# A change to a kernel

A Trainium2 kernel in Tile. Each change is traced through the code before it is run; then its result is given, and at the end why.

## The inputs

From the reference program:

~~~python
D_MODEL = 1024
BATCH = 1
SEQ = 512
DEPTH = 2
N_MIXERS = 3
HEAD_DIM = 64
DIFF_HEADS = D_MODEL // (2 * HEAD_DIM)
ATTN_QBLOCK = 128
DIL_HEADS = D_MODEL // HEAD_DIM
DIL_PATTERNS = ((128, 1), (512, 4), (2048, 16))
DIL_QBLOCK = 64
RWKV_HEADS = D_MODEL // HEAD_DIM
DECAY_LORA = 64
AAA_LORA = 64
GATE_LORA = 128
MEM_LEN = 256
XATT_HEADS = 4
D_FF = 2816
CONV_WIDTH = 3
ALPHA = (2 * DEPTH) ** 0.25
BETA = (8 * DEPTH) ** -0.25
LN_EPS = 1e-5
GN_EPS = 64e-5
NEG_INF = -1e30
N_A = len(range(0, DEPTH, N_MIXERS))
N_B = len(range(1, DEPTH, N_MIXERS))
N_C = len(range(2, DEPTH, N_MIXERS))
kernel_name = "hybrid_diff_dilated_rwkv7_encoder"
_drawn_inputs = setup_inputs
def setup_inputs(seed: int = 0) -> dict:
    key = jax.random.key(seed)
    keys = iter(jax.random.split(key, 48))
    D, F, H, N = D_MODEL, D_FF, RWKV_HEADS, HEAD_DIM
    G = len(DIL_PATTERNS)
    inv = D ** -0.5
    def normal(shape, scale):
        return jax.random.normal(next(keys), shape, jnp.float32) * scale
    def uniform(shape, lo, hi):
        return jax.random.uniform(next(keys), shape, jnp.float32, lo, hi)
    return {
        "x": normal((BATCH, SEQ, D), 1.0),
        "mem": normal((BATCH, MEM_LEN, D), 1.0),
        "diff_w_qkv": normal((N_A, D, 3 * D), inv),
        "diff_lambda": normal((N_A, 4, HEAD_DIM), 0.1),
        "diff_subln": 1.0 + normal((N_A, 2 * HEAD_DIM), 0.02),
        "diff_w_o": normal((N_A, D, D), inv * BETA),
        "dil_w_qkv": normal((N_B, D, G * 3 * D), inv),
        "dil_w_o": normal((N_B, D, D), inv * BETA),
        "rwkv_mu": uniform((N_C, 2, 6, D), 0.0, 1.0),
        "rwkv_w_rkv": normal((N_C, 3, D, D), inv),
        "rwkv_w0": uniform((N_C, 2, D), -5.0, 0.0),
        "rwkv_w1": normal((N_C, 2, D, DECAY_LORA), inv),
        "rwkv_w2": normal((N_C, 2, DECAY_LORA, D), 0.1 * DECAY_LORA ** -0.5),
        "rwkv_a0": normal((N_C, 2, D), 0.1),
        "rwkv_a1": normal((N_C, 2, D, AAA_LORA), inv),
        "rwkv_a2": normal((N_C, 2, AAA_LORA, D), 0.1 * AAA_LORA ** -0.5),
        "rwkv_g1": normal((N_C, 2, D, GATE_LORA), inv),
        "rwkv_g2": normal((N_C, 2, GATE_LORA, D), GATE_LORA ** -0.5),
        "rwkv_k_k": 0.85 + normal((N_C, 2, D), 0.02),
        "rwkv_k_a": 1.0 + normal((N_C, 2, D), 0.02),
        "rwkv_r_k": normal((N_C, H, N), 0.1),
        "rwkv_gn_g": 1.0 + normal((N_C, D), 0.02),
        "rwkv_gn_b": normal((N_C, D), 0.02),
        "rwkv_w_o": normal((N_C, D, D), inv * BETA),
        "xatt_w_q": normal((DEPTH, D, D), inv),
        "xatt_w_kv": normal((DEPTH, D, 2 * D), inv),
        "xatt_w_o": normal((DEPTH, D, D), inv * BETA),
        "ffn_w_in": normal((DEPTH, D, 2 * F), inv),
        "ffn_conv_w": normal((DEPTH, CONV_WIDTH, F), CONV_WIDTH ** -0.5),
        "ffn_conv_b": normal((DEPTH, F), 0.02),
        "ffn_w_out": normal((DEPTH, F, D), F ** -0.5 * BETA),
        "ln_g": 1.0 + normal((DEPTH, 3, D), 0.02),
        "ln_b": normal((DEPTH, 3, D), 0.02),
    }
def setup_inputs(seed=0):
    import zlib
    import numpy as np
    out = dict(_drawn_inputs(seed))
    spreads = {}
    factors = {'diff_lambda': 8.0, 'diff_subln': 22.925, 'ffn_conv_b': 8.0}
    for name, (base, spread) in spreads.items():
        noise = np.random.default_rng([zlib.crc32(name.encode()), seed]).standard_normal(out[name].shape)
        drawn = base * np.exp(spread * noise) if base else spread * noise
        out[name] = jnp.asarray(drawn.astype(out[name].dtype))
    for name, factor in factors.items():
        out[name] = (out[name] * factor).astype(out[name].dtype)
    return out
~~~

## The kernel

This version passes the check below.

~~~python
from contextlib import ExitStack
import numpy as np
import concourse.bass as bass
import concourse.tile as tile
from concourse import mybir
from concourse._compat import with_exitstack
F32 = mybir.dt.float32
F32R = mybir.dt.float32r
AF = mybir.ActivationFunctionType
ALU = mybir.AluOpType
AX = mybir.AxisListType
D = 1024
SEQ = 512
MEM = 256
FF = 2816
NJ = FF // 128
DH = 8
LH = 16
XH = 4
ALPHA = 4.0 ** 0.25
EPS = 1e-5
NEG = -1e30
LOOK = 4
LEAD = 0.15
LEADF = 0.4
LEADX = 0.35
NORM = 6500
V1_AT = 2
NORMP = 0
TURN = 400
WARM = 8
PUMP = (0, 1, 2, 4)
def _perm(a):
    n = a.shape[-1]
    return a.reshape(32, 4, 4, n).transpose(2, 1, 0, 3).reshape(SEQ, n)
def _unperm(a):
    n = a.shape[-1]
    return a.reshape(4, 4, 32, n).transpose(2, 1, 0, 3).reshape(SEQ, n)
def _kt(a):
    k, n = a.shape
    return a.reshape(k // 128, 128, n).transpose(1, 0, 2).reshape(128, -1)
def _n_unit(w, u, half):
    return _kt(w[u * 256:(u + 1) * 256, half * 512:(half + 1) * 512])
def _nat_units(w):
    return [_n_unit(w, u, half) for half in range(2) for u in range(w.shape[0] // 256)]
def _out_units(w):
    nu = w.shape[0] // 256
    return [_n_unit(w, u, half) for u, half in _out_order(nu)]
def _out_order(nu):
    if nu > 4:
        return [(u, half) for u in range(nu) for half in range(2)]
    return [(0, 0), (1, 0), (0, 1), (1, 1), (2, 0), (2, 1), (3, 0), (3, 1)]
def _t_unit(w, c0):
    return _kt(w[:, c0:c0 + 128])
def _wall(i):
    u = []
    def cross(l):
        wq, wkv, wo = i["xatt_w_q"][l], i["xatt_w_kv"][l], i["xatt_w_o"][l]
        memT = i["mem"][0].T
        a = [_kt(memT[h * 512:(h + 1) * 512]) for h in range(2)]
        b = [_t_unit(wkv, m * 128) for m in range(8)]
        b += _nat_units(wkv[:, D:])
        b += [_t_unit(wq, m * 128) for m in range(8)]
        return a, b + _out_units(wo)
    def ffn(l):
        wi, wo = i["ffn_w_in"][l], i["ffn_w_out"][l]
        a = []
        for j in range(NJ):
            a += [_t_unit(wi, j * 128), _t_unit(wi, FF + j * 128)]
        return a + _out_units(wo)
    xT = _perm(i["x"][0]).T
    w = i["diff_w_qkv"][0]
    vu = _nat_units(w[:, 2 * D:])
    for n in range(4):
        u += [_kt(xT[n * 256:(n + 1) * 256]), vu[n]]
    for h in range(DH):
        u += [_t_unit(w, h * 128), _t_unit(w, D + h * 128)]
        if h == V1_AT:
            u += vu[4:]
    a, b = cross(0)
    o = _out_units(i["diff_w_o"][0])
    u += o + a + b + ffn(0)
    w = i["dil_w_qkv"][0]
    for p in range(LH // 2):
        for g in range(3):
            for s in range(2):
                u.append(_t_unit(w, (3 * g + s) * D + p * 128))
        v = np.concatenate([w[:, (3 * g + 2) * D + p * 128:(3 * g + 2) * D + (p + 1) * 128]
                            for g in range(3)], axis=1)
        u += [_kt(v[n * 256:(n + 1) * 256]) for n in range(4)]
    a, b = cross(1)
    o = _out_units(i["dil_w_o"][0])
    u += o + a + b + ffn(1)
    return np.concatenate([np.ascontiguousarray(a).ravel() for a in u])
def _tables():
    p = np.arange(SEQ)
    r, s, w = p // 128, (p // 32) % 4, p % 32
    t = 16 * w + 4 * s + r
    s1, w1 = s[:128], w[:128]
    dt = 16 * (w1[:, None] - w1[None]) + 4 * (s1[:, None] - s1[None])
    full = np.concatenate([-np.abs(dt - dr) for dr in range(-3, 4)], axis=1)
    dil = np.zeros((128, 4, 768), np.float32)
    uu = 4 * w1 + s1
    for q in range(4):
        d0 = np.abs(t[q * 128:(q + 1) * 128, None] - t[None])
        dil[:, q, :512] = np.where(d0 <= 64, -d0, NEG)
        d1 = np.abs(uu[:, None] - uu[None])
        dil[:, q, 512:640] = np.where(d1 <= 64, -4 * d1, NEG)
        d2 = np.abs(w1[:, None] - w1[None])
        dil[:, q, 640:] = np.where(s1[:, None] == s1[None], -16 * d2, NEG)
    return full.astype(np.float32), dil.astype(np.float32).reshape(128, -1), np.eye(128, dtype=np.float32)
@with_exitstack
def encoder(ctx: ExitStack, tc: tile.TileContext, wall, xin, lam, subln, conv, lngb, tabf, tabd, eye, out):
    nc = tc.nc
    PS = bass.MemoryType.PSUM
    const = ctx.enter_context(tc.tile_pool(name="const", bufs=1))
    acts = ctx.enter_context(tc.tile_pool(name="acts", bufs=2))
    wp = ctx.enter_context(tc.tile_pool(name="wp", bufs=6))
    st = ctx.enter_context(tc.tile_pool(name="st", bufs=4))
    dram = ctx.enter_context(tc.tile_pool(name="dram", bufs=1, space=bass.MemoryType.DRAM))
    pa = ctx.enter_context(tc.tile_pool(name="pa", bufs=2, space=PS))
    ctx.enter_context(tc.manual_schedule(engines={mybir.EngineType.PE}))
    ident = const.tile([128, 128], F32, name="ident")
    mhalf = const.tile([128, 4], F32, name="mhalf")
    nc.vector.memset(mhalf, -0.5)
    nc.scalar.copy(mhalf, mhalf)
    warm = st.tile([128, D], mybir.dt.bfloat16, name="sq", bufs=1)[:, :512]
    nc.vector.memset(warm, 0.0)
    ps = pa.tile([128, 512], F32, tag="a", name="ps_a")
    for n in range(WARM):
        nc.tensor.matmul(ps, warm[:, :128], warm, start=True, stop=True)
    state = {"off": 0, "n": 0}
    plan, queue = [], []
    look = {"n": LOOK}
    def fetch(n, parts=1, eng=nc.sync):
        raw = wp.tile([128, 1024], F32, tag="raw", name=f"raw{state['n']}", bufs=4)
        o = state["off"]
        src = wall[o:o + 128 * n].rearrange("(p n) -> p n", n=n)
        for c in range(parts):
            f = sl(c, n // parts)
            state["dma"] = eng.dma_start(raw[:, f], src[:, f])
        state["off"] = o + 128 * n
        state["n"] += 1
        return raw
    def halves():
        hi = wp.tile([128, 1024], F32R, tag="whi", name=f"whi{state['n']}")
        lo = wp.tile([128, 1024], F32R, tag="wlo", name=f"wlo{state['n']}")
        return hi, lo
    def split(n):
        raw = fetch(n)
        hi, lo = halves()
        evac(raw[:, :n], hi[:, :n], lo[:, :n])
        return hi, lo
    def expect(*items):
        plan.extend(items)
    def pump(k):
        while plan and len(queue) < k:
            if callable(plan[0]):
                if not plan[0]():
                    break
                plan.pop(0)
            else:
                queue.append(split(plan.pop(0)))
    def unit():
        pump(1 + look["n"])
        return queue.pop(0)
    def evac(ps, hi, lo, scale=None):
        if scale is None:
            nc.scalar.copy(hi, ps)
            nc.vector.tensor_tensor(lo, ps, hi.bitcast(F32), op=ALU.subtract)
        else:
            nc.scalar.mul(hi, ps, scale)
            nc.vector.scalar_tensor_tensor(lo, ps, scale, hi.bitcast(F32), op0=ALU.mult, op1=ALU.subtract)
    pe = {"now": 0.0}
    due = []
    def tick(dt):
        pe["now"] += dt
        while due and due[0][0] <= pe["now"]:
            due.pop(0)[1]()
    def flush():
        while due:
            due.pop(0)[1]()
    def mm3(ps, ah, al, bh, bl, start, stop):
        nc.tensor.matmul(ps, ah, bh, start=start, stop=False)
        nc.tensor.matmul(ps, ah, bl, start=False, stop=False)
        nc.tensor.matmul(ps, al, bh, start=False, stop=stop)
        n = 1
        for d in ps.shape[1:]:
            n *= d
        tick(max(3 * 216 * n // 512, 324))
    def bank(pool, tag):
        return pool.tile([128, 512], F32, tag=tag, name="ps_" + tag)
    def sl(k, n=128):
        return slice(k * n, k * n + n)
    def t_proj(ps, act, n=SEQ):
        xh, xl = act
        wh, wl = unit()
        for k in range(8):
            mm3(ps[:, :n], wh[:, sl(k)], wl[:, sl(k)], xh[:, k, :n], xl[:, k, :n], k == 0, k == 7)
            yield 3 * 216 * n // 512
    class Halves:
        def __init__(self, pss, act):
            self.pss, self.act = pss, act
            self.us = [unit() for _ in pss]
            self.half(0)
        def half(self, hf):
            xh, xl = self.act
            t = sl(hf, 256)
            for (wh, wl), ps in zip(self.us, self.pss):
                for k in range(8):
                    mm3(ps[:, t], wh[:, sl(k)], wl[:, sl(k)], xh[:, k, t], xl[:, k, t], k == 0, k == 7)
    def run(gen):
        for _ in gen:
            pass
    def take(gen, t):
        while t > 0:
            d = next(gen, None)
            if d is None:
                break
            t -= d
    def weave(main, fills, lead):
        cur, spent = 0, 0.0
        for pos in main:
            while cur < min(int(pos), len(fills)):
                run(fills[cur][0])
                cur, spent = cur + 1, 0.0
            while cur < len(fills):
                gen, total = fills[cur][:2]
                goal = (pos + (fills[cur] + (lead,))[2] - cur) * total
                d = 0
                while spent < goal and d is not None:
                    d = next(gen, None)
                    spent += d or 0
                if d is not None:
                    break
                cur, spent = cur + 1, 0.0
        for fill in fills[cur:]:
            run(fill[0])
    def new_act(name):
        h = acts.tile([128, 8, 512], F32R, tag="ah", name=name + "h")
        l = acts.tile([128, 8, 512], F32R, tag="al", name=name + "l")
        return h, l
    def places(where):
        if not callable(where):
            return lambda n: bank(*where)
        two = []
        def at(n):
            if not two:
                two.extend(where())
            return two[n]
        return at
    class OutNorm:
        def __init__(self, ln, nk, ktile):
            self.ln, self.nk, self.ktile = ln, nk, ktile
            self.acc, self.us, self.done = {}, {}, set()
            self.order = _out_order(nk // 2)
        def part(self, u, q, hf):
            wh, wl = self.us[u, hf]
            for j in range(2):
                k = 2 * u + j
                ah, al = self.ktile(k)
                t, w = sl(q), sl(j, 512)
                mm3(self.acc[q][hf], ah[:, t], al[:, t], wh[:, w], wl[:, w], k == 0, k == self.nk - 1)
                yield 648
            self.done.add((u, q, hf))
        def load(self, u, hf):
            while (u, hf) not in self.us:
                self.us[self.order.pop(0)] = unit()
        def early(self, q, banks):
            self.acc[q] = banks()
            for u, hf in _out_order(4)[:6]:
                self.load(u, hf)
                yield from self.part(u, q, hf)
        def finish(self, banks, first, res, last, turns, lead_in, rows=None):
            ln, nu = self.ln, self.nk // 2
            with ExitStack() as c:
                if rows is None:
                    tp = c.enter_context(tc.tile_pool(name=f"tail{ln}", bufs=1, reuse_waits="tile"))
                    rows = lambda n: tp.tile([128, D], F32, name=f"row{n}")
                gb = [rows(n) for n in range(2)]
                for n in range(2):
                    nc.scalar.dma_start(gb[n], bass.AP(lngb.tensor, lngb.offset + (ln * 2 + n) * D,
                                                       [[0, 128], [1, D]]))
                xs = [rows(2 + q) for q in range(4)]
                tmp = rows(6)
                for q in range(4):
                    nc.scalar.dma_start(xs[q], res[sl(q), :])
                ynext, act = None, None
                if not last:
                    ynext = dram.tile([SEQ, D], F32, name=f"y{ln}")
                    act = new_act(f"x{ln}")
                def left(u, q, hf):
                    if (u, q, hf) not in self.done:
                        run(self.part(u, q, hf))
                look["n"] = 0
                for us, qs in first:
                    for u in us:
                        self.load(*u)
                    for q in qs:
                        if q not in self.acc:
                            self.acc[q] = banks(q)
                    for u in us:
                        for q in qs:
                            left(u[0], q, u[1])
                ready = 0.0
                for q in range(4):
                    for n, hf in ((q, 0), (1, 0), (q, 1)) if q == 0 else ((q, 0), (q, 1)):
                        for u in range(nu):
                            self.load(u, hf)
                            left(u, n, hf)
                    with tc.high_priority(offset=NORMP):
                        self.norm(q, xs[q], gb, out if last else ynext, tmp)
                    pump(PUMP[q])
                    if not last:
                        ready = max(ready, pe["now"]) + NORM
                        for n in range(2):
                            due.append((ready + 700 * n,
                                        lambda q=q, n=n, x=xs[q], where=places(turns(q)):
                                        self.turn(q, n, x, act, where(n))))
                look["n"] = LOOK
                led = lead_in(act)
                flush()
                return act, ynext, led
        def norm(self, q, xs, gb, dst, tmp):
            sm = st.tile([128, 6], F32, name="sm6", tag="sm6")
            for hf in range(2):
                f = sl(hf, 512)
                nc.vector.scalar_tensor_tensor(xs[:, f], xs[:, f], ALPHA, self.acc[q][hf],
                                               op0=ALU.mult, op1=ALU.add, accum_out=sm[:, hf:hf + 1])
            nmu, ss, ve, rs = (sm[:, n:n + 1] for n in range(2, 6))
            nc.vector.tensor_scalar(nmu, sm[:, 0:1], sm[:, 1:2], -1.0 / D, op0=ALU.add, op1=ALU.mult)
            sq = st.tile([128, D], mybir.dt.bfloat16, name="sq", bufs=1)
            nc.scalar.activation(sq, xs, AF.Square, bias=nmu, accum_out=ss)
            for n in range(2):
                f = sl(n, 512)
                nc.vector.scalar_tensor_tensor(tmp[:, f], xs[:, f], nmu, gb[0][:, f], op0=ALU.add, op1=ALU.mult)
            nc.vector.tensor_scalar(ve, ss, 1.0 / D, EPS, op0=ALU.mult, op1=ALU.add)
            nc.gpsimd.tensor_tensor(rs, ve, mhalf[:, 0:1], op=ALU.pow)
            for n in range(2):
                f = sl(n, 512)
                nc.vector.scalar_tensor_tensor(xs[:, f], tmp[:, f], rs, gb[1][:, f], op0=ALU.mult, op1=ALU.add)
                nc.scalar.dma_start(dst[sl(q), f], xs[:, f])
        def turn(self, q, n, xs, act, ps):
            tps = ps.rearrange("p (a b) -> p a b", b=128)
            for k in range(4):
                nc.tensor.transpose(tps[:, k, :], xs[:, sl(n * 4 + k)], ident)
            pe["now"] += 440
            d = (slice(None), sl(n, 4), sl(q))
            with tc.high_priority(offset=TURN):
                evac(tps, act[0][d], act[1][d])
    def mem_load(mt):
        if mt is None:
            return False
        for n in range(2):
            raw = fetch(1024)
            f = sl(n, 4)
            evac(raw, mt[0][:, f, :].rearrange("p a b -> p (a b)"), mt[1][:, f, :].rearrange("p a b -> p (a b)"))
        return True
    def mem_keys(mt, kv, ms):
        for m in ms:
            ps = bank(pa, "a")
            run(t_proj(ps, mt, MEM))
            evac(ps[:, :MEM], kv[0][:, m, :], kv[1][:, m, :])
    def mem_values(mt, kv, pz):
        mh, ml = mt
        for hf in range(2):
            pss = [bank(pz, "o") for q in range(2)]
            for u in range(4):
                wh, wl = unit()
                for q in range(2):
                    for j in range(2):
                        k = 2 * u + j
                        w = sl(j, 512)
                        mm3(pss[q], mh[:, k, sl(q)], ml[:, k, sl(q)], wh[:, w], wl[:, w], k == 0, k == 7)
            for q in range(2):
                evac(pss[q], kv[2][:, q, sl(hf, 512)], kv[3][:, q, sl(hf, 512)])
    def stack_q(ps, q0, q1, s0, s1):
        a, b = slice(0, 64), slice(64, 128)
        nc.scalar.mul(q0[a, :], ps[a, :], s0)
        nc.scalar.mul(q1[b, :], ps[b, :], s1)
        nc.vector.scalar_tensor_tensor(q0[b, :], ps[a, :], s0, q0[a, :].bitcast(F32), op0=ALU.mult, op1=ALU.subtract)
        nc.vector.scalar_tensor_tensor(q1[a, :], ps[b, :], s1, q1[b, :].bitcast(F32), op0=ALU.mult, op1=ALU.subtract)
    def stack_k(ps, k0, k1, kl):
        a, b = slice(0, 64), slice(64, 128)
        nc.scalar.copy(k0[a, :], ps[a, :])
        nc.scalar.copy(k1[b, :], ps[b, :])
        nc.vector.tensor_tensor(kl[a, :], ps[a, :], k0[a, :].bitcast(F32), op=ALU.subtract)
        nc.vector.tensor_tensor(kl[b, :], ps[b, :], k1[b, :].bitcast(F32), op=ALU.subtract)
        nc.scalar.copy(k0[b, :], ps[a, :])
        nc.scalar.copy(k1[a, :], ps[b, :])
    def stacked_scores(S, c, t, qs, ks, kl):
        h = sl(c, 64)
        nc.tensor.matmul(S, qs[c][:, t], ks[c], start=True, stop=False)
        nc.tensor.matmul(S, qs[c][h, t], kl[h, :], start=False, stop=True)
    def diff_attention(act, oT, pz, vp, ap, on_):
        V = vp.tile([128, 4, D], F32, name="V")
        tab = vp.tile([128, 896], F32, name="tabf")
        sub = vp.tile([128, 128], F32, name="sub")
        lm = vp.tile([128, 4, 64], F32, name="lm")
        lp = vp.tile([128, 2, 64], F32, name="lp")
        ls = vp.tile([128, 4], F32, name="ls")
        nlam = vp.tile([128, 1], F32, name="nlam")
        def vproj0():
            pss = [bank(pa, "a") if q < 2 else bank(pz, "o") for q in range(4)]
            xh, xl = act
            for u in range(4):
                n = 1 if u else 2
                raws = fetch(1024, n), fetch(1024, n, nc.sync if u else nc.scalar)
                wh, wl = halves()
                for c in range(n):
                    f, w = slice(2 * u + c, 2 * u + 2 if c or n == 1 else 2 * u + 1), sl(c, 1024 // n)
                    evac(raws[0][:, w], xh[:, f, :].rearrange("p a b -> p (a b)"),
                         xl[:, f, :].rearrange("p a b -> p (a b)"))
                    evac(raws[1][:, w], wh[:, w], wl[:, w])
                for j in range(2):
                    k = 2 * u + j
                    w = sl(j, 512)
                    for q in range(4):
                        mm3(pss[q], xh[:, k, sl(q)], xl[:, k, sl(q)], wh[:, w], wl[:, w], k == 0, k == 7)
            for q in range(4):
                (nc.scalar.copy if q % 2 else nc.vector.tensor_copy)(V[:, q, 0:512], pss[q])
        def vproj1():
            us = [unit() for _ in range(4)]
            for q in range(4):
                ps = bank(pa, "a")
                for k in range(8):
                    wh, wl = us[k // 2]
                    w = sl(k % 2, 512)
                    mm3(ps, act[0][:, k, sl(q)], act[1][:, k, sl(q)], wh[:, w], wl[:, w], k == 0, k == 7)
                    yield 648
                (nc.scalar.copy if q % 2 else nc.vector.tensor_copy)(V[:, q, 512:1024], ps)
        qk = {}
        def proj(h):
            sc = 0.125 * 2.0 ** (h + 1)
            ps = bank(pa, "a")
            yield from t_proj(ps, act)
            q = [ap.tile([128, 512], F32R, tag=f"q{c}", name="q") for c in range(2)]
            stack_q(ps, q[0], q[1], sc, sc)
            ps = bank(pa, "a")
            yield from t_proj(ps, act)
            k = [ap.tile([128, 512], F32R, tag=f"k{c}", name="k") for c in range(3)]
            stack_k(ps, *k)
            qk[h] = q, k[:2], k[2]
            if h == V1_AT:
                yield from vproj1()
        def scores(h, q):
            slope = 2.0 ** -(h + 1)
            es = []
            sm = st.tile([128, 2], F32, name="sm")
            for c in range(2):
                S = bank(pz, "s")
                stacked_scores(S, c, sl(q), *qk[h])
                u = ap.tile([128, 512], F32, tag=f"u{c}", name="u")
                m = st.tile([128, 1], F32, tag=f"m{c}", name="m")
                nc.vector.tensor_tensor_reduce(out=u, in0=S, in1=tab[:, (3 - q) * 128:(7 - q) * 128],
                                               scale=-slope, scalar=3.0e38, op0=ALU.add, op1=ALU.min, accum_out=m)
                nc.scalar.activation(u, u, AF.Exp, bias=m, scale=-1.0, accum_out=sm[:, c:c + 1])
                es.append(u)
            rc = st.tile([128, 2], F32, name="rc")
            nc.vector.reciprocal(rc, sm)
            nc.vector.tensor_scalar_mul(rc[:, 1:2], rc[:, 1:2], nlam)
            nc.vector.tensor_scalar_mul(es[0], es[0], rc[:, 0:1])
            nc.vector.scalar_tensor_tensor(es[0], es[1], rc[:, 1:2], es[0], op0=ALU.mult, op1=ALU.add)
            return es[0]
        def turn(p):
            tp = bank(pz, "t").rearrange("p (a b) -> p a b", b=128)
            for k in range(4):
                nc.tensor.transpose(tp[:, k, :], p[:, sl(k)], ident)
            PT = ap.tile([128, 4, 128], F32, tag="PT", name="PT")
            nc.scalar.copy(PT, tp)
            return PT
        def values(h, q, PT, on):
            o = bank(pz, "o")[:, :128]
            for k in range(4):
                nc.tensor.matmul(o, PT[:, k, :], V[:, k, sl(h)], start=k == 0, stop=k == 3)
            sq = ap.tile([128, 128], F32, tag="sq", name="sq")
            ss = st.tile([128, 2], F32, name="ss")
            nc.scalar.activation(sq, o, AF.Square, accum_out=ss[:, 0:1])
            nc.vector.tensor_scalar(ss[:, 1:2], ss[:, 0:1], 1.0 / 128, EPS, op0=ALU.mult, op1=ALU.add)
            rr = st.tile([128, 1], F32, name="rr")
            nc.gpsimd.tensor_tensor(rr, ss[:, 1:2], mhalf[:, 0:1], op=ALU.pow)
            nc.vector.scalar_tensor_tensor(on[:, q, :], o, rr, sub, op0=ALU.mult, op1=ALU.mult)
        def close(h, on):
            tp = bank(pz, "t")
            for q in range(4):
                nc.tensor.transpose(tp[:, sl(q)], on[:, q, :], ident)
            evac(tp, oT[0][:, h, :], oT[1][:, h, :])
        late = on_.early(1, lambda: [bank(pz, "s") for _ in range(2)])
        def main():
            n = 4 * DH
            P, PT, on = {}, {}, {}
            for i in range(n + 3):
                seg = min(i // 4, DH - 1)
                base = (i - 4 * seg) / (4.0 if seg < DH - 1 else 6.0)
                step = 1.0 / 12 if seg < DH - 1 else 1.0 / 18
                yield seg + base
                if i < n:
                    P[i] = scores(i // 4, i % 4)
                else:
                    take(late, 2000)
                yield seg + base + step
                if 0 <= i - 1 < n:
                    PT[i - 1] = turn(P.pop(i - 1))
                yield seg + base + 2 * step
                j = i - 2
                if 0 <= j < n:
                    if j % 4 == 0:
                        on[j // 4] = ap.tile([128, 4, 128], F32, tag="on", name="on")
                    values(j // 4, j % 4, PT.pop(j), on[j // 4])
                j = i - 3
                if 0 <= j < n and j % 4 == 3:
                    close(j // 4, on.pop(j // 4))
        vproj0()
        with tc.issue_after(state["dma"].ins):
            nc.sync.dma_start(tab, tabf)
            nc.sync.dma_start(ident, eye)
            nc.sync.dma_start(sub, bass.AP(subln.tensor, subln.offset, [[0, 128], [1, 128]]))
            nc.sync.dma_start(lm, bass.AP(lam.tensor, lam.offset, [[0, 128], [64, 4], [1, 64]]))
        nc.vector.tensor_scalar_mul(sub, sub, 0.8)
        nc.vector.tensor_tensor(lp[:, 0, :], lm[:, 0, :], lm[:, 1, :], op=ALU.mult)
        nc.vector.tensor_tensor(lp[:, 1, :], lm[:, 2, :], lm[:, 3, :], op=ALU.mult)
        nc.vector.reduce_sum(ls[:, 0:2], lp, axis=AX.X)
        nc.scalar.activation(ls[:, 2:4], ls[:, 0:2], AF.Exp)
        nc.vector.scalar_tensor_tensor(nlam, ls[:, 3:4], -0.2, ls[:, 2:3], op0=ALU.add, op1=ALU.subtract)
        run(proj(0))
        weave(main(), [(proj(h + 1), 10368 * (3 if h + 1 == V1_AT else 1)) for h in range(DH - 1)]
              + [(on_.early(0, lambda: [bank(pa, "a") for _ in range(2)]), 7776)], LEADF)
        run(late)
    def dil_attention(act, oT, pools, vp, ap, on_, led):
        tab = vp.tile([128, 4, 768], F32, name="tabd")
        nc.scalar.dma_start(tab.rearrange("p a b -> p (a b)"), tabd)
        NP = LH // 2
        qkv = {}
        def place(p, g, s, ps):
            sc = [0.125 * 2.0 ** ((2 * p + c + 1) / 2.0) for c in range(2)]
            if g == 0 and s == 0:
                q = [ap.tile([128, 512], F32R, tag=f"q{c}", name="q") for c in range(2)]
                stack_q(ps, q[0], q[1], sc[0], sc[1])
                return q
            if g == 0:
                k = [ap.tile([128, 512], F32R, tag=f"k{c}", name="k") for c in range(3)]
                stack_k(ps, *k)
                return k
            f = ap.tile([128, 512], F32, tag=f"f{g}{s}", name="f")
            if s == 0:
                for c in range(2):
                    nc.scalar.mul(f[sl(c, 64), :], ps[sl(c, 64), :], sc[c])
            else:
                nc.vector.tensor_copy(f, ps)
            return f
        led.half(1)
        led = [place(0, n // 2, n % 2, ps) for n, ps in enumerate(led.pss)]
        psS, pt = pools()
        def proj(p):
            r = led if p == 0 else []
            for n in range(len(r), 6):
                ps = bank(pa, "a")
                yield from t_proj(ps, act)
                r.append(place(p, n // 2, n % 2, ps))
            us = [unit() for _ in range(4)]
            V = ap.tile([128, 4, 384], F32, tag="V", name="V")
            for q in range(4):
                ps = bank(pa, "a")[:, :384]
                for k in range(8):
                    wh, wl = us[k // 2]
                    w = sl(k % 2, 384)
                    mm3(ps, act[0][:, k, sl(q)], act[1][:, k, sl(q)], wh[:, w], wl[:, w], k == 0, k == 7)
                    yield 486
                (nc.scalar.copy if q % 2 else nc.vector.tensor_copy)(V[:, q, :], ps)
            qkv[p] = r, V
        def scores(p, q, c):
            (q0, k0, q1, k1, q2, k2), V = qkv[p]
            t, b = sl(q), sl(c, 64)
            S = psS.tile([128, 1024], F32, tag="s", name="S")
            stacked_scores(S[:, :512], c, t, q0, k0[:2], k0[2])
            nc.tensor.matmul(S[:, 512:640], q1[b, t], k1[b, t], start=True, stop=True)
            nc.tensor.matmul(S[:, 640:768], q2[b, t], k2[b, t], start=True, stop=True)
            u = ap.tile([128, 768], F32, tag="u", name="u", bufs=2)
            m = st.tile([128, 1], F32, tag="m", name="m")
            slope = 2.0 ** (-(2 * p + c + 1) / 2.0)
            nc.vector.tensor_tensor_reduce(out=u, in0=S[:, :768], in1=tab[:, q, :], scale=-slope,
                                           scalar=3.0e38, op0=ALU.add, op1=ALU.min, accum_out=m)
            sm = st.tile([128, 2], F32, name="sm")
            nc.scalar.activation(u, u, AF.Exp, bias=m, scale=-1.0, accum_out=sm[:, 0:1])
            nc.vector.reciprocal(sm[:, 1:2], sm[:, 0:1])
            nc.vector.tensor_scalar_mul(u, u, sm[:, 1:2])
            return u
        def turn(u, PT, n):
            tp = bank(pt, "t")[:, :384].rearrange("p (a b) -> p a b", b=128)
            for k in range(3):
                nc.tensor.transpose(tp[:, k, :], u[:, sl(3 * n + k)], ident)
            (nc.vector.tensor_copy if n else nc.scalar.copy)(PT[:, sl(n, 3), :], tp)
        def values(p, q, PTs):
            V = qkv[p][1]
            o = bank(pt, "t")[:, :128]
            for n in range(6):
                for c in range(2):
                    vt = n if n < 4 else q
                    vc = (0 if n < 4 else n - 3) * 128 + c * 64
                    nc.tensor.matmul(o[sl(c, 64), :], V[:, vt, vc:vc + 64], PTs[c][:, n, :],
                                     start=n == 0, stop=n == 5)
            evac(o, oT[0][:, p, sl(q)], oT[1][:, p, sl(q)])
        def two_banks():
            ps = psS.tile([128, 1024], F32, tag="s", name="S")
            return ps[:, :512], ps[:, 512:]
        late = on_.early(1, two_banks)
        def main():
            n = 8 * NP
            us, PTs = {}, {}
            for i in range(n + 2):
                pos = min(i / 8.0, NP - 1 + (i - 8 * (NP - 1)) / 10.0)
                step = 1 / 8.0 if pos < NP - 1 else 1 / 10.0
                yield pos
                j = i - 2
                if j >= 0:
                    PTs[j] = ap.tile([128, 6, 128], F32, tag="PT", name="PT", bufs=3)
                    for h in range(2):
                        turn(us[j], PTs[j], h)
                        yield pos + 0.2 * step * (h + 1)
                if i < n:
                    us[i] = scores(i // 8, i // 2 % 4, i % 2)
                else:
                    take(late, 2600)
                yield pos + 0.7 * step
                if j >= 0 and j % 2 == 1:
                    values(j // 8, j // 2 % 4, [PTs.pop(j - 1), PTs.pop(j)])
        run(proj(0))
        weave(main(), [(proj(p + 1), 46656) for p in range(NP - 1)]
              + [(on_.early(0, lambda: [bank(pa, "a") for _ in range(2)]), 7776)], LEAD)
        run(late)
        return two_banks, pt
    def cross_attention(act, kv, oT, pz, ap, on_):
        kh, kl, vh, vl = kv
        qs = {}
        def proj(h):
            qh = ap.tile([128, 2, 512], F32R, tag="xqh", name="xqh")
            ql = ap.tile([128, 2, 512], F32R, tag="xql", name="xql")
            for n in range(2):
                ps = bank(pa, "a")
                yield from t_proj(ps, act)
                evac(ps, qh[:, n, :], ql[:, n, :], 0.0625)
            qs[h] = qh, ql
        def scores(h, q):
            qh, ql = qs[h]
            t = sl(q)
            S = bank(pz, "s")[:, :MEM]
            for e in range(2):
                m = 2 * h + e
                mm3(S, qh[:, e, t], ql[:, e, t], kh[:, m, :], kl[:, m, :], e == 0, e == 1)
            mx = st.tile([128, 1], F32, tag="m", name="mx")
            nc.vector.reduce_max(mx, S, axis=AX.X, negate=True)
            e_ = ap.tile([128, MEM], F32, tag="e", name="e", bufs=4)
            sm = st.tile([128, 2], F32, name="sm")
            nc.scalar.activation(e_, S, AF.Exp, bias=mx, scale=1.0, accum_out=sm[:, 0:1])
            nc.vector.reciprocal(sm[:, 1:2], sm[:, 0:1])
            nc.vector.tensor_scalar_mul(e_, e_, sm[:, 1:2])
            return e_
        def values(h, PT):
            for e in range(2):
                o = bank(pz, "o")
                for k in range(2):
                    cc = slice(h * 256 + e * 128, h * 256 + e * 128 + 128)
                    mm3(o, vh[:, k, cc], vl[:, k, cc], PT[0][:, k, :], PT[1][:, k, :], k == 0, k == 1)
                evac(o, oT[0][:, 2 * h + e, :], oT[1][:, 2 * h + e, :])
        late = on_.early(1, lambda: [bank(pz, "s") for _ in range(2)])
        def main():
            n = 4 * XH
            es, tp, PT = {}, None, {}
            for i in range(n + 3):
                seg = min(i // 4, XH - 1)
                base = (i - 4 * seg) / (4.0 if seg < XH - 1 else 6.0)
                step = 1.0 / 8 if seg < XH - 1 else 1.0 / 12
                yield seg + base
                if i < n:
                    es[i] = scores(i // 4, i % 4)
                else:
                    take(late, 2000)
                yield seg + base + step
                j = i - 1
                if 0 <= j < n:
                    h, q = j // 4, j % 4
                    if q == 0:
                        PT[h] = [ap.tile([128, 2, 512], F32R, tag="PT" + x, name="PT" + x) for x in "hl"]
                    if q % 2 == 0:
                        tp = bank(pz, "t").rearrange("p (a b) -> p a b", b=256)
                    e_ = es.pop(j)
                    for k in range(2):
                        nc.tensor.transpose(tp[:, k, sl(q % 2)], e_[:, sl(k)], ident)
                    if q % 2 == 1:
                        f = sl(q // 2, 256)
                        evac(tp, PT[h][0][:, :, f], PT[h][1][:, :, f])
                j = i - 2
                if 0 <= j < n and j % 4 == 3:
                    values(j // 4, PT.pop(j // 4))
        run(proj(0))
        weave(main(), [(proj(h + 1), 10368) for h in range(XH - 1)]
              + [(on_.early(0, lambda: [bank(pa, "a") for _ in range(2)]), 7000, 0.4)], LEADX)
        run(late)
    def ffn(l, act, pz, hs, led):
        with ExitStack() as c:
            gp = c.enter_context(tc.tile_pool(name=f"gp{l}", bufs=2, reuse_waits="tile"))
            cw = gp.tile([128, NJ, 4], F32, name="cw", bufs=1)
            nc.scalar.dma_start(cw, conv[l])
            def tail(j, pg, pv):
                g = gp.tile([128, 512], F32, tag="g", name="g")
                nc.scalar.activation(g, pg, AF.Identity, bias=cw[:, j, 3:4], scale=cw[:, j, 1:2])
                for w, dst, src in ((2, (0, 384), 128), (2, (384, 480), 32), (2, (480, 511), 1),
                                    (0, (128, 512), 0), (0, (32, 128), 384), (0, (1, 32), 480)):
                    n = dst[1] - dst[0]
                    d = g[:, dst[0]:dst[1]]
                    nc.vector.scalar_tensor_tensor(d, pg[:, src:src + n], cw[:, j, w:w + 1], d,
                                                   op0=ALU.mult, op1=ALU.add)
                nc.scalar.activation(g, g, AF.Gelu)
                h = gp.tile([128, 512], F32, tag="h", name="h")
                nc.vector.tensor_tensor(h, g, pv, op=ALU.mult)
                hi, lo = hs(j)
                nc.scalar.copy(hi, h)
                nc.vector.tensor_tensor(lo, h, hi.bitcast(F32), op=ALU.subtract)
            led.half(1)
            pss = led.pss
            tail(0, pss[0], pss[1])
            tail(1, pss[2], pss[3])
            for j in range(2, NJ):
                pg, pv = bank(pa, "a"), bank(pz, "o")
                run(t_proj(pg, act))
                run(t_proj(pv, act))
                tail(j, pg, pv)
    def others(name):
        return tc.tile_pool(name=name, bufs=2, space=PS, reuse_waits="tile")
    act = new_act("x")
    res = xin
    mems = [{}, {}]
    U = [1024] * 8
    for l in range(2):
        if l == 0:
            expect(*U, *U, *([1024] * 4))
        else:
            for p in range(LH // 2):
                expect(*([1024] * 6 + [768] * 4))
        expect(*U, lambda m=mems[l]: mem_load(m.get("mt")))
        expect(*U, *U, *U, *U, *([1024] * (3 * NJ)))
    for l in range(2):
        mt_kv = mems[l]
        oT = new_act(f"o{l}")
        o_ = oT
        on = OutNorm(3 * l, 8, lambda k, o_=o_: (o_[0][:, k, :], o_[1][:, k, :]))
        with ExitStack() as cz:
            c2, c3 = ExitStack(), ExitStack()
            def memory():
                kvp = c2.enter_context(tc.tile_pool(name=f"kv{l}", bufs=1, reuse_waits="tile"))
                kv = [kvp.tile([128, 8, MEM] if n < 2 else [128, 2, D], F32R, name=f"kv{n}") for n in range(4)]
                mp = c3.enter_context(tc.tile_pool(name=f"mp{l}", bufs=1, reuse_waits="tile"))
                mt_kv["mt"] = [mp.tile([128, 8, MEM], F32R, name="m" + x) for x in "hl"]
                return kv
            if l == 0:
                pz = cz.enter_context(others("pz0"))
                with ExitStack() as c:
                    vp = c.enter_context(tc.tile_pool(name="vp0", bufs=1, reuse_waits="tile"))
                    ap = c.enter_context(tc.tile_pool(name="ap0", bufs=2, reuse_waits="tile"))
                    diff_attention(act, oT, pz, vp, ap, on)
                kv = memory()
                act, res, _ = on.finish(lambda q: [bank(pz, "t" if q == 2 else "o") for _ in range(2)],
                                        [(((0, 0), (1, 0)), (2, 3))], res, False,
                                        lambda q: (pa, "a") if q == 0 else (pz, "s"),
                                        lambda a: mem_keys(mt_kv["mt"], kv, range(3)))
            else:
                with ExitStack() as cp:
                    def pools():
                        cpz.close()
                        return cp.enter_context(others("psS")), cp.enter_context(others("pt"))
                    with ExitStack() as c:
                        vp = c.enter_context(tc.tile_pool(name="vp1", bufs=1, reuse_waits="tile"))
                        ap = c.enter_context(tc.tile_pool(name="ap1", bufs=2, reuse_waits="tile"))
                        two, pt = dil_attention(act, oT, pools, vp, ap, on, led)
                    kv = memory()
                    act, res, _ = on.finish(lambda q: two() if q == 2 else [bank(pt, "t") for _ in range(2)],
                                            [(((0, 0), (1, 0)), (2, 3))], res, False,
                                            lambda q: two if q else (pa, "a"),
                                            lambda a: mem_keys(mt_kv["mt"], kv, range(3)))
                pz = cz.enter_context(others("pz1"))
            with c3:
                mem_keys(mt_kv["mt"], kv, range(3, 8))
                mem_values(mt_kv["mt"], kv, pz)
            oT = new_act(f"c{l}")
            o2 = oT
            on = OutNorm(3 * l + 1, 8, lambda k, o_=o2: (o_[0][:, k, :], o_[1][:, k, :]))
            with ExitStack() as c:
                ap = c.enter_context(tc.tile_pool(name=f"xa{l}", bufs=2, reuse_waits="tile"))
                cross_attention(act, kv, oT, pz, ap, on)
            act, res, led = on.finish(lambda q: [bank(pz, "t" if q == 2 else "o") for _ in range(2)],
                                      [(((0, 0), (1, 0)), (2, 3))], res, False,
                                      lambda q: (pa, "a") if q == 0 else (pz, "s"),
                                      lambda a: Halves([bank(pa, "a"), bank(pz, "o"), bank(pa, "a"), bank(pz, "o")], a))
            c2.close()
            with ExitStack() as c:
                fp = c.enter_context(tc.tile_pool(name=f"ff{l}", bufs=1, reuse_waits="tile"))
                f8 = new_act(f"f{l}")
                g8 = [fp.tile([128, 2, 512], F32R, tag=f"g{n}", name="g") for n in range(NJ - 8)]
                def hs(j, f8=f8, g8=g8):
                    return tuple(x[:, j, :] for x in f8) if j < 8 else (g8[j - 8][:, 0, :], g8[j - 8][:, 1, :])
                ffn(l, act, pz, hs, led)
                where = [(pa, "a"), (pz, "s"), (pz, "t"), (pz, "o")]
                first = [(us, qs) for us in [((0, 0), (0, 1), (1, 0), (1, 1))] for qs in ((1, 2), (0, 3))]
                first += [(((u, 0), (u, 1)), (1, 2, 0, 3)) for u in range(2, 8)]
                act, res, led = OutNorm(3 * l + 2, NJ, hs).finish(
                    lambda q: [bank(*where[q]) for _ in range(2)], first, res, l == 1,
                    lambda q: where[q] if q < 2 else (pz, "s"),
                    lambda a: Halves([bank(pa, "a"), bank(pa, "a"), bank(pz, "t"), bank(pz, "t")], a) if a else None,
                    lambda n: fp.tile([128, D], F32, tag=f"g{n}", name="row"))
            if l == 0:
                cpz = cz.pop_all()
def kernel(**inputs):
    import concourse.bacc as _bacc
    import concourse.tile as _tile
    from concourse import mybir as _mybir
    from concourse.bass_utils import run_bass_kernel_spmd as _run
    i = {k: np.asarray(v) for k, v in inputs.items()}
    tabf, tabd, eye = _tables()
    cw = np.concatenate([i["ffn_conv_w"], i["ffn_conv_b"][:, None]], axis=1)
    ins = {
        "wall": _wall(i),
        "x": _perm(i["x"][0]),
        "lam": i["diff_lambda"][0],
        "subln": i["diff_subln"],
        "conv": cw.reshape(2, 4, NJ, 128).transpose(0, 3, 2, 1),
        "lngb": np.stack([i["ln_g"].reshape(6, D), i["ln_b"].reshape(6, D)], axis=1),
        "tabf": tabf,
        "tabd": tabd,
        "eye": eye,
    }
    nc = _bacc.Bacc("TRN2", target_bir_lowering=False, num_devices=1)
    arrays, args = {}, []
    for name, a in ins.items():
        a = np.ascontiguousarray(a)
        arrays[f"in_{name}_dram"] = a
        args.append(nc.dram_tensor(f"in_{name}_dram", a.shape, _mybir.dt.from_np(a.dtype), kind="ExternalInput").ap())
    args.append(nc.dram_tensor("out_0_dram", (SEQ, D), F32, kind="ExternalOutput").ap())
    with _tile.TileContext(nc) as tc:
        encoder(tc, *args)
    r = _run(nc, [arrays], core_ids=[0])
    return np.ascontiguousarray(_unperm(r.results[0]["out_0_dram"])).reshape(1, SEQ, D)
~~~

## The check

Each version is built for the chip and then run in the instruction-level simulator with its race detector on. The run must end, and the outputs must be finite and agree with the reference within bounds. A version can fail by a data race, a semaphore race, a deadlock, NaN or inf, wrong values, a read of memory that it has not written, or a refusal by the build. The simulator fills memory that was never written with NaN and refuses most reads of bytes that still belong to an earlier tile. Tile gives a tile its slot at its first write; tiles of one tag take their slots in the order in which the code first writes them, while other ready work may be reordered; a deadlock over slots is found when the kernel is built.

## Change 1, to the kernel above

~~~diff
--- before.py
+++ after.py
@@ -24,8 +24,12 @@
 LEAD = 0.15
 LEADF = 0.4
 LEADX = 0.35
-NORM = 6500
+NORM = 7000
 V1_AT = 2
+S1, S2, S3 = 0.25, 0.5, 0.75
+LAG = 2
+UB = 3
+KEYS = 400
 NORMP = 0
 TURN = 400
 WARM = 8
@@ -360,7 +364,8 @@
         for m in ms:
             ps = bank(pa, "a")
             run(t_proj(ps, mt, MEM))
-            evac(ps[:, :MEM], kv[0][:, m, :], kv[1][:, m, :])
+            with tc.high_priority(offset=KEYS):
+                evac(ps[:, :MEM], kv[0][:, m, :], kv[1][:, m, :])
     def mem_values(mt, kv, pz):
         mh, ml = mt
         for hf in range(2):
@@ -450,7 +455,7 @@
             for c in range(2):
                 S = bank(pz, "s")
                 stacked_scores(S, c, sl(q), *qk[h])
-                u = ap.tile([128, 512], F32, tag=f"u{c}", name="u")
+                u = ap.tile([128, 512], F32, tag=f"u{c}", name="u", bufs=UB if c == 0 else 2)
                 m = st.tile([128, 1], F32, tag=f"m{c}", name="m")
                 nc.vector.tensor_tensor_reduce(out=u, in0=S, in1=tab[:, (3 - q) * 128:(7 - q) * 128],
                                                scale=-slope, scalar=3.0e38, op0=ALU.add, op1=ALU.min, accum_out=m)
@@ -489,25 +494,26 @@
         def main():
             n = 4 * DH
             P, PT, on = {}, {}, {}
-            for i in range(n + 3):
+            for i in range(n + LAG + 2):
                 seg = min(i // 4, DH - 1)
-                base = (i - 4 * seg) / (4.0 if seg < DH - 1 else 6.0)
-                step = 1.0 / 12 if seg < DH - 1 else 1.0 / 18
+                base = (i - 4 * seg) / (4.0 if seg < DH - 1 else LAG + 5.0)
+                step = 1.0 / 12 if seg < DH - 1 else 1.0 / (3 * LAG + 15)
                 yield seg + base
                 if i < n:
                     P[i] = scores(i // 4, i % 4)
                 else:
                     take(late, 2000)
                 yield seg + base + step
-                if 0 <= i - 1 < n:
-                    PT[i - 1] = turn(P.pop(i - 1))
+                j = i - LAG
+                if 0 <= j < n:
+                    PT[j] = turn(P.pop(j))
                 yield seg + base + 2 * step
-                j = i - 2
+                j = i - LAG - 1
                 if 0 <= j < n:
                     if j % 4 == 0:
                         on[j // 4] = ap.tile([128, 4, 128], F32, tag="on", name="on")
                     values(j // 4, j % 4, PT.pop(j), on[j // 4])
-                j = i - 3
+                j = i - LAG - 2
                 if 0 <= j < n and j % 4 == 3:
                     close(j // 4, on.pop(j // 4))
         vproj0()
@@ -575,7 +581,7 @@
             stacked_scores(S[:, :512], c, t, q0, k0[:2], k0[2])
             nc.tensor.matmul(S[:, 512:640], q1[b, t], k1[b, t], start=True, stop=True)
             nc.tensor.matmul(S[:, 640:768], q2[b, t], k2[b, t], start=True, stop=True)
-            u = ap.tile([128, 768], F32, tag="u", name="u", bufs=2)
+            u = ap.tile([128, 768], F32, tag="u", name="u", bufs=3)
             m = st.tile([128, 1], F32, tag="m", name="m")
             slope = 2.0 ** (-(2 * p + c + 1) / 2.0)
             nc.vector.tensor_tensor_reduce(out=u, in0=S[:, :768], in1=tab[:, q, :], scale=-slope,
@@ -607,23 +613,25 @@
         def main():
             n = 8 * NP
             us, PTs = {}, {}
-            for i in range(n + 2):
-                pos = min(i / 8.0, NP - 1 + (i - 8 * (NP - 1)) / 10.0)
-                step = 1 / 8.0 if pos < NP - 1 else 1 / 10.0
+            for i in range(n + 3):
+                pos = min(i / 8.0, NP - 1 + (i - 8 * (NP - 1)) / 11.0)
+                step = 1 / 8.0 if pos < NP - 1 else 1 / 11.0
+                j = i - 2
                 yield pos
-                j = i - 2
-                if j >= 0:
+                if 0 <= j < n:
                     PTs[j] = ap.tile([128, 6, 128], F32, tag="PT", name="PT", bufs=3)
-                    for h in range(2):
-                        turn(us[j], PTs[j], h)
-                        yield pos + 0.2 * step * (h + 1)
+                    turn(us[j], PTs[j], 0)
+                yield pos + S1 * step
+                if j >= 2 and j % 2 == 0:
+                    values((j - 2) // 8, (j - 2) // 2 % 4, [PTs.pop(j - 2), PTs.pop(j - 1)])
+                yield pos + S2 * step
                 if i < n:
                     us[i] = scores(i // 8, i // 2 % 4, i % 2)
                 else:
                     take(late, 2600)
-                yield pos + 0.7 * step
-                if j >= 0 and j % 2 == 1:
-                    values(j // 8, j // 2 % 4, [PTs.pop(j - 1), PTs.pop(j)])
+                yield pos + S3 * step
+                if 0 <= j < n:
+                    turn(us.pop(j), PTs[j], 1)
         run(proj(0))
         weave(main(), [(proj(p + 1), 46656) for p in range(NP - 1)]
               + [(on_.early(0, lambda: [bank(pa, "a") for _ in range(2)]), 7776)], LEAD)
~~~

### Trace

1. The hunks in order.
- Constants: `NORM` 6500 → 7000 (the delay before `turn` calls are traced); new `S1`, `S2`, `S3`, `LAG`, `UB`, `KEYS`.
- `mem_keys`: `evac` of a `pa` bank into `kv[0]`, `kv[1]` moves under `high_priority(offset=KEYS)`.
- diff `scores`: tag `u0` gets 3 slots of 2 KiB, `u1` stays at 2.
- diff `main`: 36 trips instead of 35; `turn` trails `scores` by 2, `values` by 3, `close` by 4.
- dil `scores`: tag `u` (3 KiB) goes from 2 to 3 slots.
- dil `main`: 67 trips; the two `turn` halves are split around `values` and `scores`; `values` moves to the next even `j`.

2. `NORM`. `Halves.half(0)` reads tokens 0..255 of `act`, so is `turn` for q=0 and q=1 still traced before it? In the cross finish, count from the norm of q=0, at t0. The due times are 7000/7700 for q=0 and 14000/14700 for q=1, since `ready = max(ready, pe["now"]) + NORM`. The q=1 part takes 1296, q=2 takes 2592+5184=7776, and q=3 takes 7776. With the q=0 turns (880) the clock is 9952 after q=2, and it is 17728 before the q=1 turns are counted. That is past 14700, so both are traced first. In the FFN finish, q=1 takes 3888 and q=2 takes 7776, giving 12544 after the q=0 turns; q=3 reaches 20320, again past 14700. The attention finishes use `mem_keys` as lead-in, which does not read `act`, and `flush()` traces what remains. The suspicion closes.

3. `KEYS`. Can a priority put the evacuation before its matmuls? The read of `ps[:, :MEM]` depends on the matmuls that write it, and Tile tracks that dependency. PE order is manual and unchanged. The copy goes to SBUF on ScalarE, the subtraction runs on VectorE; the operands are those of the old lines. It closes.

4. diff `u0`. At trip i, `P[i] = scores(...)` writes a new `u0` while `P[i-2]` and `P[i-1]` are live, and `turn(P.pop(j))` with j=i-2 comes after. Trip 3 needs the slot of P[0], whose transposes are traced in trip 2. Three slots suffice. `u1` is consumed inside `scores`.

5. diff `PT` and `on`. Trip 3 traces `turn(1)`, then `values(0)`: two `PT` live, two slots. Trip 7 creates `on[1]` through `values(4)`, then `close(0)` runs (j=3): two `on` live, two slots. The last trip, i=35, gives `close` j=31. No index is missed.

6. diff weave. The last segment has base up to (35-28)/7=1, so the position reaches 8, as 6/6 did before. `early(0)` reads oT tile k=4 after 5184 of its 7776, at about position 7.27. `close(5)` is traced in trip 27, at position 6.75. Tiles 0..5 are therefore written first. `late` takes both `s` banks from trip 32, after the last `scores`. It closes.

7. dil loop by hand. Trip 2 (j=0): turn half 0 of us[0], scores(2), turn half 1 by `us.pop(0)`. Trip 4 (j=2): `PTs[2]` half 0, then `values` pops PTs 0 and 1: three `PT` live, three slots. Trip 5 (j=3): PTs 2 and 3 live. Trip 66 (j=64): no turn, and `values(7, 3, ...)` pops 62 and 63. Scores(i) needs the `u` slot of i-3, whose second half is turned in trip i-1. Three slots are needed and three are given.

8. dil slots shared by pairs p and p+2. `values` for the last block of p now falls at i=8p+10, position about p+1.28. There proj(p+2) has a goal of 0.43*46656, about 20000, while its V projection begins only at 31104. The last scores of p come at p+0.9375, where the goal is 4082, below the 5184 that ends the first projection. No circular wait is seen. `pt` banks are each taken and copied out in order. `early(0)` starts at 6.85, and `values(5)` ends at i=50, before it.

9. Space. Does the extra `u` slot fit while dil attention runs? The Trainium skill's SBUF page gives 224 KiB per partition less 16 KiB of DMA scratch, about 208 KiB usable, 212992 bytes. Open during dil attention:
- `acts`: `ah`, `al`, 2 slots each of 16384: 65536.
- `wp`: raw 4*4096, whi 6*4096, wlo 6*4096: 65536.
- `st` tile `sq`: 1024 bf16, 2048. `const`: ident 512, mhalf 16.
- `vp1`: tabd 4*768*4 = 12288.
- `ap1`: q0, q1 2*2*2048 = 8192; k0..k2 3*2*2048 = 12288; four `f` tags 4*2*2048 = 16384; V 2*6144 = 12288; u 3*3072 = 9216; PT 3*3072 = 9216. Together 67584.

The total is 65536+65536+2048+512+16+12288+67584 = 213520, which is 528 bytes over 212992. The small `st` tiles are not yet counted: tags sm6, m0, m1, m, sm, rc, ss, rr, 4 slots each, about 1 KiB if a slot takes 32 bytes.

10. Is that limit consistent with the passing code? Before the change dil needed 213520-3072 = 210448 plus about 1 KiB, under 212992. The largest other sum is an attention finish: the seven tail rows 28672, kv 32768, mp 16384 = 77824, plus 133648 for the base = 211472, plus about 1 KiB = near 212500. Both fit 212992, the second with only some 500 bytes left. So the constant is not contradicted, and the enlarged dil stage is the first to cross it. Could any of its terms be absent? `act` and `oT` are both in use and each `acts` tag has 2 slots; the `wp` pool is open for the whole program; `kv0` and `ff0` are closed before. None drops out.

11. diff growth: `ap0` becomes 8+12+6+4+4+1+4 = 39 KiB and `vp0` about 22 KiB. With a base of about 131.5 KiB the total is well below the limit. Only the dil stage is affected.

12. Weighing. The reordered loops, slot lifetimes and turn timing all close. The one finding is space: `u` with `bufs=3` puts the dil stage at 213520 bytes plus small tiles against 212992. It is independent of schedule and met when pools are placed at build. Residual doubt is the exact usable size, which the skill gives only approximately. The forecast is a refusal for lack of SBUF space.

Verdict before the run: the build refuses it (chance of passing: 24 in 100).

### Result

The version was refused by the build.

~~~text
ValueError: Not enough space for pool "ap1" with 66 kb per partition, max_allocated=0 in MemoryType.SB. There was 64.3125 kb per partition left
  Pool allocated at kernel.py:781
  line 847, in kernel: encoder(tc, *args)
~~~

## Trying a fix

Step 9 found it: its 67584 bytes for `ap1` are the message's 66 kb, against 64.3125 kb left. A repair must supply 1.6875 kb; the reordered loop needs all three `u` slots, so the 2 KiB `sq` scratch in `st` goes instead.

~~~diff
--- before.py
+++ after.py
@@ -129,5 +129,5 @@
     nc.vector.memset(mhalf, -0.5)
     nc.scalar.copy(mhalf, mhalf)
-    warm = st.tile([128, D], mybir.dt.bfloat16, name="sq", bufs=1)[:, :512]
+    warm = wp.tile([128, 2 * D], mybir.dt.bfloat16, tag="raw", name="warm", bufs=4)[:, :512]
     nc.vector.memset(warm, 0.0)
     ps = pa.tile([128, 512], F32, tag="a", name="ps_a")
@@ -334,6 +334,5 @@
             nmu, ss, ve, rs = (sm[:, n:n + 1] for n in range(2, 6))
             nc.vector.tensor_scalar(nmu, sm[:, 0:1], sm[:, 1:2], -1.0 / D, op0=ALU.add, op1=ALU.mult)
-            sq = st.tile([128, D], mybir.dt.bfloat16, name="sq", bufs=1)
-            nc.scalar.activation(sq, xs, AF.Square, bias=nmu, accum_out=ss)
+            nc.scalar.activation(tmp, xs, AF.Square, bias=nmu, accum_out=ss)
             for n in range(2):
                 f = sl(n, 512)
~~~

Dropping `sq` frees 2048 bytes, so about 66.3125 kb should face the 66 kb of `ap1`. `warm` borrows a 4096-byte `raw` slot; the fifth `raw` tile waits for the warm-up matmuls, which need no weights. The squares in `tmp` are never read, and the vector writes that follow wait for them. The margin is only 0.3125 kb, and a slot deadlock in the reordered loops, hidden so far, remains the chief risk. Chance of passing: 85 in 100.

The patched version passed the check.

The run confirms that freeing 2 KiB lets the build place its pools with `bufs=3` and both reordered loops kept; it was not run on a chip. The patch cures the fault. It adds waits: vector writes to `tmp` wait for the square, and the next square for their last read. The try's "needs all three `u` slots" is too strong. By the printed code, with two slots the write of `u` in `scores(i)` would wait for the second `turn` half of `us[i - 2]`, which comes later in the same trip and does not depend on that write. The new loop with `bufs=2`, a pool of 63 KiB, was not run. Another place is `tabd`, whose last 256 columns repeat for every `q`, though `in1` would then no longer be one slice `tab[:, q, :]`; this was not run.

## Why change 1 failed

The deciding rule is the message's: a pool must fit in what its partition has left beside the pools that are open with it, whatever the schedule. The figure of about 208 KiB usable comes from the Trainium skill's SBUF page. Before the change, `bufs=2` kept the pool at 63 KiB, so it fitted with 1.3125 KiB over.

On a chip. The build refuses this version, so no program exists and nothing reaches a chip.

The trace in hindsight. Step 9 decided it. Its 528 bytes over, plus about 1 KiB of small tiles, compares with 1728 reported; the remaining 176 or so is not itemised by the message.

Step 10, "only some 500 bytes left": adding `vp1`'s 12 KiB back to 64.3125 gives 76.3125 KiB against 76, so 320 bytes.

Step 7, "Three slots are needed": three tiles are live in the traced order, but by the code a third slot only spares a wait, as said under the fix.

Step 6, `close(5)` "traced in trip 27, at position 6.75": that is the trip's first yield; the last yield before it is 6.75 + 2/12, about 6.92, still before 7.27.

The result settles the doubt about the space as far as this pool needs it. The message does not print the total usable size. The loop orders pass in the patched version, which keeps them.

To carry over. When a change adds a slot, a tag or a larger tile, add up in bytes every pool open at that moment, long-lived ones included, and compare with the usable SBUF per partition. Here one 3 KiB slot exceeded a spare 1.3125 KiB.
